# A change to a kernel

A Trainium2 kernel in Tile for eight cores. Each change is traced through the code before it is run; then its result is given, and at the end why.

## The inputs

From the reference program:

~~~python
D_MODEL = 1024
BATCH = 1
SEQ = 1024
DEPTH = 1
N_SB_HEADS = 8
SB_HEAD_DIM = 64
SB_WIDTH = N_SB_HEADS * SB_HEAD_DIM
POOL_WINDOWS = (2, 4, 8, 16)
N_POOL_GROUPS = len(POOL_WINDOWS)
POOL_GROUP_DIM = 128
POOL_WIDTH = N_POOL_GROUPS * POOL_GROUP_DIM
MIX_WIDTH = SB_WIDTH + POOL_WIDTH
IN_PROJ_WIDTH = 3 * SB_WIDTH + POOL_WIDTH
Q_BLOCK = 128
N_EXPERT_GROUPS = 4
EXPERTS_PER_GROUP = 4
N_EXPERTS = N_EXPERT_GROUPS * EXPERTS_PER_GROUP
TOP_K_IN_GROUP = 2
EXPERT_HIDDEN = 512
DEEPNORM_ALPHA = (2.0 * DEPTH) ** 0.25
DEEPNORM_BETA = (8.0 * DEPTH) ** -0.25
LN_EPS = 1e-5
N_MOD = 6
kernel_name = "hybrid_stickbreak_pool_hmoe_deepnorm_adaln"
_drawn_inputs = setup_float32
def setup_float32(seed: int = 0) -> dict:
    key = jax.random.key(0)
    ks = jax.random.split(key, 20)
    f32 = jnp.float32
    n = lambda k, shape, s: jax.random.normal(k, shape, f32) * s
    d = D_MODEL
    w_in = n(ks[4], (DEPTH, d, IN_PROJ_WIDTH), d ** -0.5)
    v_cols = jnp.zeros((IN_PROJ_WIDTH,), f32).at[2 * SB_WIDTH:3 * SB_WIDTH].set(1.0)
    w_in = w_in * (1.0 + (DEEPNORM_BETA - 1.0) * v_cols)
    return {
        "x": n(ks[0], (BATCH, SEQ, d), 1.0),
        "c": n(ks[1], (BATCH, d), 1.0),
        "w_ada": n(ks[2], (DEPTH, d, N_MOD * d), 0.1 * d ** -0.5),
        "b_ada": n(ks[3], (DEPTH, N_MOD * d), 0.01),
        "w_in": w_in,
        "w_pool": n(ks[5], (DEPTH, N_POOL_GROUPS, POOL_GROUP_DIM, POOL_GROUP_DIM), POOL_GROUP_DIM ** -0.5),
        "pool_scale": 1.0 + n(ks[6], (DEPTH, POOL_WIDTH), 0.05),
        "w_out": n(ks[7], (DEPTH, MIX_WIDTH, d), DEEPNORM_BETA * MIX_WIDTH ** -0.5),
        "ln1_g": 1.0 + n(ks[8], (DEPTH, d), 0.02),
        "ln1_b": n(ks[9], (DEPTH, d), 0.02),
        "w_router_group": n(ks[10], (DEPTH, d, N_EXPERT_GROUPS), d ** -0.5),
        "b_router_group": n(ks[11], (DEPTH, N_EXPERT_GROUPS), 0.01),
        "w_router_expert": n(ks[12], (DEPTH, d, N_EXPERTS), d ** -0.5),
        "b_router_expert": n(ks[13], (DEPTH, N_EXPERTS), 0.01),
        "w_gate": n(ks[14], (DEPTH, N_EXPERTS, d, EXPERT_HIDDEN), d ** -0.5),
        "w_up": n(ks[15], (DEPTH, N_EXPERTS, d, EXPERT_HIDDEN), DEEPNORM_BETA * d ** -0.5),
        "w_down": n(ks[16], (DEPTH, N_EXPERTS, EXPERT_HIDDEN, d), DEEPNORM_BETA * EXPERT_HIDDEN ** -0.5),
        "ln2_g": 1.0 + n(ks[17], (DEPTH, d), 0.02),
        "ln2_b": n(ks[18], (DEPTH, d), 0.02),
    }
def setup_float32(seed=0):
    import zlib
    import numpy as np
    out = dict(_drawn_inputs(seed))
    spreads = {}
    factors = {'b_ada': 6.167,
     'pool_scale': 3.402,
     'ln1_g': 24.574,
     'ln1_b': 23.372,
     'b_router_group': 200.0,
     'b_router_expert': 200.0,
     'ln2_g': 23.757,
     'ln2_b': 23.998,
     'w_router_expert': 19.226,
     'w_router_group': 6.523,
     'w_gate': 5.814,
     'w_up': 5.431,
     'w_down': 5.434}
    for name, (base, spread) in spreads.items():
        noise = np.random.default_rng([zlib.crc32(name.encode()), seed]).standard_normal(out[name].shape)
        drawn = base * np.exp(spread * noise) if base else spread * noise
        out[name] = __import__('jax').numpy.asarray(drawn.astype(out[name].dtype))
    for name, factor in factors.items():
        out[name] = (out[name] * factor).astype(out[name].dtype)
    return out
def setup_inputs():
    return {k: jnp.asarray(v).astype(jnp.bfloat16) for k, v in setup_float32(0).items()}
~~~

## The kernel

This version passes the check below.

~~~python
import numpy as np
import concourse.bass as bass
from concourse import mybir
from concourse.libnrt import TRN2_NUM_CORES_PER_NODE, PhysicalAddress, get_dma_mask_from_physical, logical_to_physical_core_id
F32 = mybir.dt.float32
F16 = mybir.dt.float16
BF = mybir.dt.bfloat16
U32 = mybir.dt.uint32
ACT = mybir.ActivationFunctionType
OP = mybir.AluOpType
AX = mybir.AxisListType
ALPHA = 2.0 ** 0.25
EPS = 1e-5
GROUPS = [list(range(8))]
CAP = 40
def _to_rank0(logical, node):
    me = logical_to_physical_core_id(logical, node, trn_type="TRN2")
    dst = logical_to_physical_core_id(logical - logical % 8, node, trn_type="TRN2")
    return me, dst, get_dma_mask_from_physical(me, dst)
def input_shard_spec():
    ax = ("core_a", "core_b", "hbm")
    return {
        "x": (None, ax, None),
        "c": (None, ax),
        "w_ada": (None, ax, None),
    }
def _pool_consts():
    b = np.zeros((4, 128, 3, 128), np.float32)
    for g, w in enumerate((2, 4, 8, 16)):
        for t in range(128):
            for s in range(128):
                if 0 <= t - s < w:
                    b[g, s, 0, t] = 1.0 / w
                    b[g, s, 2, t] = 1.0 / min(t + 1, w)
                if 0 <= t + 128 - s < w:
                    b[g, s, 1, t] = 1.0 / w
            b[g, t, 0, t] -= 1.0
            b[g, t, 2, t] -= 1.0
    return b.astype(np.float16)
def kernel(tc, ins, outs):
    from contextlib import ExitStack
    nc = tc.nc
    V, S, T, G, SY = nc.vector, nc.scalar, nc.tensor, nc.gpsimd, nc.sync
    pid = nc.partition_id()
    idx = np.arange(128)
    poolc = nc.inline_tensor(_pool_consts(), name="poolc")
    tri_np = np.zeros((128, 5, 128), np.float16)
    tri_np[:, 0, :] = -1.0 * (idx[:, None] >= idx[None, :])
    tri_np[:, 1, :] = -1.0
    tri_np[:, 2, :] = np.eye(128)
    tri_np[:, 3, :] = (idx[:, None] <= idx[None, :])
    tri_np[:, 4, :] = -30000.0 * (idx[:, None] >= idx[None, :])
    tric = nc.inline_tensor(tri_np, name="tric")
    eyec = nc.inline_tensor(np.eye(128, dtype=np.float32), name="eyec")
    iotac = nc.inline_tensor(np.tile(np.arange(1, CAP + 1, dtype=np.float16)[None, :], (128, 16)), name="iotac")
    misc_np = np.zeros((128, 16), np.float32)
    misc_np[:, 0:16] = np.arange(16)[None, :]
    miscc = nc.inline_tensor(misc_np, name="miscc")
    with ExitStack() as ctx:
        ep = ctx.enter_context
        cst = ep(tc.tile_pool(name="cst", bufs=1))
        wk = ep(tc.tile_pool(name="wk", bufs=2))
        wka = ep(tc.tile_pool(name="wka", bufs=4))
        big = ep(tc.tile_pool(name="big", bufs=1))
        psA = ep(tc.tile_pool(name="psA", bufs=6, space=bass.MemoryType.PSUM))
        psO = ep(tc.tile_pool(name="psO", bufs=2, space=bass.MemoryType.PSUM))
        def pst(name, shape=(128, 512), dt=F32):
            return psA.tile(list(shape), dt, name=name, tag="a")
        xo = big.tile([128, 1024], BF, name="xo")
        SY.dma_start(out=xo[:], in_=ins["x"][0])
        tri = cst.tile([128, 5, 128], F16, name="tri")
        S.dma_start(out=tri[:], in_=tric[:, :, :])
        cT = cst.tile([128, 1], BF, name="cT")
        S.dma_start(out=cT[:], in_=ins["c"].rearrange("a p -> p a"))
        wada = big.tile([128, 6144], BF, name="wada", tag="sp")
        SY.dma_start(out=wada[:, 0:2048], in_=ins["w_ada"][0, :, 0:2048])
        bad = cst.tile([48, 128], BF, name="bad")
        S.dma_start(out=bad[:], in_=ins["b_ada"].rearrange("a (t p) -> (a t) p", p=128))
        win = big.tile([128, 8, 4, 64], BF, name="win", tag="win")
        wsrc = ins["w_in"][0].rearrange("(k p) (s c) -> p k s c", p=128, c=512)
        for s in range(4):
            SY.dma_start(out=win[:, :, s, :], in_=wsrc[:, :, s, bass.ds(pid * 64, 64)])
        ident16 = tri[:, 2, :]
        idb = cst.tile([128, 128], BF, name="idb")
        G.tensor_copy(idb[:], ident16)
        half = cst.tile([128, 8], F32, name="half")
        G.memset(half[:], -0.5)
        warm = cst.tile([128, 8], F32, name="warm")
        G.memset(warm[:], 1.0)
        G.tensor_tensor(warm[:, 0:1], warm[:, 0:1], half[:, 0:1], OP.pow)
        def stats(srcs, nm, eps):
            s6 = cst.tile([128, len(srcs), 6], F32, name=nm + "s")
            mvx = cst.tile([128, 2], F32, name=nm + "m")
            rr = cst.tile([128, 1], F32, name=nm + "r")
            for h, a in enumerate(srcs):
                V.bn_stats(s6[:, h, :], a)
            V.bn_aggr(mvx[:], s6[:])
            V.tensor_scalar(rr[:], mvx[:, 1:2], eps, None, OP.add)
            G.tensor_tensor(rr[:], rr[:], half[:, 0:1], OP.pow)
            return mvx[:, 0:1], rr[:, 0:1]
        zero = cst.tile([128, 512], F16, name="zero")
        G.memset(zero[:], 0.0)
        hTs = [big.tile([128, 4, CAP, 8], BF, name="hT%d" % x) for x in range(2)]
        mu0, rr0 = stats([xo[:, 0:512], xo[:, 512:1024]], "l0", EPS)
        xn = big.tile([128, 1024], F16, name="xn", tag="xn")
        xT = big.tile([128, 8, 128], F16, name="xT", tag="xT")
        xg = [big.tile([128, 8, 4, 128], F16, name="xg%d" % h, tag="xg%d" % h) for h in range(2)]
        for h in range(2):
            V.tensor_scalar(xn[:, h * 512:(h + 1) * 512], xo[:, h * 512:(h + 1) * 512], mu0, rr0, OP.subtract, OP.mult)
            pt = pst("pt", (128, 4, 128), F16)
            for i in range(4):
                k = h * 4 + i
                T.transpose(pt[:, i, :], xn[:, k * 128:(k + 1) * 128], ident16)
            (S.copy if h else V.tensor_copy)(xT[:, h * 4:(h + 1) * 4], pt[:])
        def keep_warm(n, lhsT, rhs):
            pwm = pst("pwm")
            for i in range(n):
                T.matmul(pwm[:], lhsT, rhs, start=True, stop=True)
        cs = cst.tile([128, 1], F16, name="cs")
        S.activation(cs[:], cT[:], ACT.Silu)
        pbd = pst("pbd", (128, 48), BF)
        T.transpose(pbd[:], bad[:], idb[0:48, 0:48])
        bsc = cst.tile([128, 48], F32, name="bsc")
        V.tensor_scalar(bsc[:], pbd[:], 0.125, None, OP.mult)
        mym = cst.tile([128, 48], F32, name="mym")
        modA = cst.tile([128, 8, 16], F32, name="modA")
        modB = cst.tile([128, 8, 32], F32, name="modB")
        mp = cst.tile([128, 48], F32, name="mp")
        def matvec(t0, t1):
            pm = pst("pm")
            for t in range(t0, t1):
                T.matmul(pm[:, t:t + 1], wada[:, t * 128:(t + 1) * 128], cs[:, 0:1], start=True, stop=True)
            V.tensor_tensor(mym[:, t0:t1], pm[:, t0:t1], bsc[:, t0:t1], OP.add)
        wbot = big.tile([128, 4, 1024], BF, name="wbot")
        wtop = big.tile([128, 4, 1024], BF, name="wtop", tag="wt")
        wpl = cst.tile([64, 8, 128], BF, name="wpl")
        psc = cst.tile([128, 4], BF, name="psc")
        psc32 = cst.tile([128, 4], F32, name="psc32")
        lnr = big.tile([128, 4, 1024], BF, name="lnr")
        bm = cst.tile([128, 3, 128], F16, name="bm")
        wr = cst.tile([128, 8, 20], BF, name="wr")
        br = cst.tile([128, 20], BF, name="br")
        iot = cst.tile([128, 16, CAP], F16, name="iot")
        msc = cst.tile([128, 16], F32, name="msc")
        eye32 = cst.tile([128, 128], F32, name="eye32")
        with tc.collective(replica_groups=GROUPS, shared_outs=[xg[0][:], xg[1][:], modA[:]], sems=3) as cc:
            rA, r0, r1 = cc.sems
            matvec(0, 16)
            keep_warm(9, ident16, tri[:, 0:4, :])
            iA = cc.remote_dma_broadcast_einops(modA[:], mym[:, 0:16], remote_sem=rA, repeat="R p f -> S p R f")
            i0 = cc.remote_dma_broadcast_einops(xg[0][:].rearrange("p r k t -> p r (k t)"), xT[:, 0:4].rearrange("p k t -> p (k t)"), remote_sem=r0, repeat="R p f -> S p R f")
            i1 = cc.remote_dma_broadcast_einops(xg[1][:].rearrange("p r k t -> p r (k t)"), xT[:, 4:8].rearrange("p k t -> p (k t)"), remote_sem=r1, repeat="R p f -> S p R f")
            cc.wait_inc(rA, iA, acquire=[modA[:]])
            for t in (wada[0:1, 2048:2049], wbot[0:1, 0, 0:1], wtop[:, 0, 0:1], lnr[:, :, 0:1], wpl[0:1, 0, 0:1], bm[0:1, 0, 0:1], psc[0:1, 0:1], wr[0:1, 0, 0:5], br[0:1, 0:5], iot[0:1, 0, 0:1], msc[0:1, 0:1], eye32[0:1, 0:1]):
                src = modA[0:t.shape[0], 0, 0:1]
                if t.shape[-1] == 5:
                    src = modA[0:1, 0, 0:5]
                if len(t.shape) == 3:
                    src = modA[:, 0, 0:4].unsqueeze(2)
                V.tensor_copy(t, src)
            SY.dma_start(out=wada[:, 2048:], in_=ins["w_ada"][0, :, 2048:])
            SY.dma_start(out=bm[:], in_=poolc[bass.ds(pid // 2, 1), :, :, :].rearrange("o p a b -> p (o a) b"))
            SY.dma_start(out=wpl[:], in_=ins["w_pool"][0].rearrange("g (h c) e -> c (g h) e", c=64))
            SY.dma_start(out=psc[:], in_=ins["pool_scale"].rearrange("a (g e) -> e (a g)", e=128))
            SY.dma_start(out=wbot[:], in_=ins["w_out"][0, 512:1024, :].rearrange("(g p) n -> p g n", p=128))
            for r in range(8):
                SY.dma_start(out=wtop[16 * r:16 * r + 16], in_=ins["w_out"][0, 64 * r:64 * r + 64, :].rearrange("(h q) n -> q h n", q=16))
            V.tensor_reduce(mp[:, 0:16], modA[:].rearrange("p r t -> p t r"), AX.X, OP.add)
            cc.wait_inc(r0, i0, acquire=[xg[0][:]])
            cc.wait_inc(r1, i1, acquire=[xg[1][:]])
        V.tensor_scalar(mp[:, 8:16], mp[:, 8:16], 1.0, None, OP.add)
        sh16 = cst.tile([128, 8], F16, name="sh16")
        V.tensor_copy(sh16[:], mp[:, 0:8])
        sc1 = mp[:, 8:16]
        ws = big.tile([128, 8, 256], F16, name="ws", tag="ws")
        for k in range(8):
            if k % 3 < 2:
                V.tensor_scalar(ws[:, k], win[:, k].rearrange("p s c -> p (s c)"), sc1[:, k:k + 1], None, OP.mult)
            else:
                S.activation(ws[:, k], win[:, k].rearrange("p s c -> p (s c)"), ACT.Copy, scale=sc1[:, k:k + 1])
        pb = pst("pb")
        for j in range(2):
            for k in range(8):
                T.matmul(pb[:, j:j + 1], win[:, k, 2 * j:2 * j + 2, :].rearrange("p s c -> p (s c)"), sh16[:, k:k + 1], start=(k == 0), stop=(k == 7))
        bqk = cst.tile([128, 2], F32, name="bqk")
        V.tensor_copy(bqk[:], pb[:, 0:2])
        S.activation(warm[:, 1:2], warm[:, 0:1], ACT.Softplus)
        qT = big.tile([128, 1024], F16, name="qT")
        G.memset(qT[64:128], 0.0)
        kT = big.tile([128, 1024], F16, name="kT")
        G.memset(kT[64:128], 0.0)
        pq = [pst("pq%d" % h) for h in range(2)]
        for kh in range(2):
            for h in range(2):
                for i in range(4):
                    k = kh * 4 + i
                    T.matmul(pq[h][:], ws[:, k, 0:128], xg[kh][:, 4 * h:4 * h + 4, i, :], start=(k == 0), stop=(k == 7))
        for h in range(2):
            V.tensor_scalar(qT[0:64, h * 512:(h + 1) * 512], pq[h][0:64], bqk[0:64, 0:1], 0.125, OP.add, OP.mult)
            S.activation(kT[0:64, h * 512:(h + 1) * 512], pq[h][64:128], ACT.Identity, bias=bqk[64:128, 0:1])
        vp = big.tile([128, 8, 128], F16, name="vp")
        vpT = big.tile([128, 1024], F16, name="vpT")
        def proj_vp(h):
            pv = pst("pv")
            for k in range(8):
                T.matmul(pv[:], ws[:, k, 128:256], xg[k // 4][:, 4 * h:4 * h + 4, k % 4, :], start=(k == 0), stop=(k == 7))
            V.tensor_scalar(vpT[:, h * 512:(h + 1) * 512], pv[:], bqk[:, 1:2], None, OP.add)
        def turn_vp(h):
            pt = pst("ptv", (128, 4, 128), F16)
            for i in range(4):
                T.transpose(pt[:, i, :], vpT[:, h * 512 + i * 128:h * 512 + (i + 1) * 128], ident16)
            V.tensor_copy(vp[:, h * 4:(h + 1) * 4, :], pt[:])
        spt = big.tile([128, 4608], F16, name="spt", tag="sp")
        sst = big.tile([128, 3584], F16, name="sst", tag="ss")
        offs, n0 = {}, 0
        for h in range(2):
            for kb in range(4 * h + 4):
                offs[kb, h] = n0 - max(kb * 128, h * 512)
                n0 += (h + 1) * 512 - max(kb * 128, h * 512)
        offs2, n0 = {}, 0
        for h in range(2):
            for kb in range(4 * h + 3):
                a = max((kb + 1) * 128, h * 512)
                offs2[kb, h] = n0 - a
                n0 += (h + 1) * 512 - a
        def sp(kb, h, a, e):
            o = offs[kb, h]
            return spt[:, o + a:o + e]
        def ss(kb, h, a, e):
            o = offs2[kb, h]
            return sst[:, o + a:o + e]
        def rng(kb, h):
            lo = kb * 128
            return lo, max(lo, h * 512), (h + 1) * 512
        def logits(pz, kb, h, last):
            lo, a, e = rng(kb, h)
            o = h * 512
            dg = lo >= h * 512
            T.matmul(pz[:, a - o:], kT[:, lo:lo + 128], qT[:, a:e], start=True, stop=(last and not dg))
            if dg:
                T.matmul(pz[:, a - o:a - o + 128], ident16, tri[:, 4, :], start=False, stop=last)
        def soft(h, kbs):
            for kb in kbs:
                lo, a, e = rng(kb, h)
                pz = pst("pz")
                logits(pz, kb, h, True)
                S.activation(sp(kb, h, a, e), pz[:, a - h * 512:], ACT.Softplus)
                if kb > 0:
                    if lo >= h * 512:
                        V.tensor_copy(ss(kb - 1, h, a, a + 128), sp(kb, h, a, a + 128))
                        if a + 128 < e:
                            V.tensor_tensor(ss(kb - 1, h, a + 128, e), ss(kb, h, a + 128, e), sp(kb, h, a + 128, e), OP.add)
                    else:
                        V.tensor_tensor(ss(kb - 1, h, a, e), ss(kb, h, a, e), sp(kb, h, a, e), OP.add)
        po = [psO.tile([128, 512], F32, name="po%d" % h, tag="o") for h in range(2)]
        def weights(h, kb):
            o = h * 512
            lo, a, e = rng(kb, h)
            pz = pst("pz2")
            logits(pz, kb, h, False)
            a2 = a + 128 if lo >= o else a
            T.matmul(pz[:, a - o:], tri[:, 0, :], sp(kb, h, a, e), start=False, stop=(a2 >= e))
            if a2 < e:
                T.matmul(pz[:, a2 - o:], tri[:, 1, :], ss(kb, h, a2, e), start=False, stop=True)
            at = wka.tile([128, 512], F16, name="at")
            S.activation(at[:, a - o:], pz[:, a - o:], ACT.Exp)
            return h, kb, at
        def values(h, kb, at):
            o = h * 512
            lo, a, e = rng(kb, h)
            T.matmul(po[h][:, a - o:], vp[:, kb, :], at[:, a - o:], start=(kb == 0), stop=(kb == 4 * h + 3))
        snd = big.tile([64, 8, 128], F16, name="snd", tag="xT")
        sndp = big.tile([64, 8, 128], F16, name="sndp")
        def pool(h):
            pp = pst("pp")
            for i in range(4):
                b = h * 4 + i
                o = pp[0:64, i * 128:(i + 1) * 128]
                if b == 0:
                    T.matmul(o, vp[:, 0, 64:128], bm[:, 2, :], start=True, stop=True)
                else:
                    T.matmul(o, vp[:, b, 64:128], bm[:, 0, :], start=True, stop=False)
                    T.matmul(o, vp[:, b - 1, 64:128], bm[:, 1, :], start=False, stop=True)
            V.tensor_copy(sndp[:, h * 4:(h + 1) * 4].rearrange("p s t -> p (s t)"), pp[0:64])
        wg = big.tile([128, 2, 8, 512], BF, name="wg", tag="wg")
        wu = big.tile([128, 2, 8, 512], BF, name="wu")
        wd = big.tile([128, 2, 4, 1024], BF, name="wd")
        SY.dma_start(out=wr[:, :, 0:4], in_=ins["w_router_group"][0].rearrange("(k p) n -> p k n", p=128))
        SY.dma_start(out=wr[:, :, 4:20], in_=ins["w_router_expert"][0].rearrange("(k p) n -> p k n", p=128))
        SY.dma_start(out=br[:, 0:4], in_=ins["b_router_group"][0:1, :].to_broadcast([128, 4]))
        SY.dma_start(out=br[:, 4:20], in_=ins["b_router_expert"][0:1, :].to_broadcast([128, 16]))
        SY.dma_start(out=iot[:].rearrange("p a b -> p (a b)"), in_=iotac[:, :])
        SY.dma_start(out=msc[:], in_=miscc[:, :])
        SY.dma_start(out=eye32[:], in_=eyec[:, :])
        for t in (wg[0:1, 0, 0, 0:1], wu[0:1, 0, 0, 0:1], wd[0:1, 0, 0, 0:1]):
            V.tensor_copy(t, modA[0:1, 0, 0:1])
        for j, n in enumerate(("ln1_g", "ln1_b", "ln2_g", "ln2_b")):
            SY.dma_start(out=lnr[:, j, :], in_=ins[n][0:1, :].to_broadcast([128, 1024]))
        def load_expert(x):
            SY.dma_start(out=wg[:, x], in_=ins["w_gate"][0, bass.ds(pid + 8 * x, 1)].rearrange("o (k p) n -> p (o k) n", p=128))
            SY.dma_start(out=wu[:, x], in_=ins["w_up"][0, bass.ds(pid + 8 * x, 1)].rearrange("o (k p) n -> p (o k) n", p=128))
            SY.dma_start(out=wd[:, x], in_=ins["w_down"][0, bass.ds(pid + 8 * x, 1)].rearrange("o (k p) n -> p (o k) n", p=128))
        load_expert(0)
        G.tensor_copy(psc32[:], psc[:])
        soft(0, (3, 2, 1, 0))
        proj_vp(0)
        with tc.collective(replica_groups=GROUPS, shared_outs=[modB[:]], sems=1) as cc:
            (rB,) = cc.sems
            matvec(16, 48)
            iB = cc.remote_dma_broadcast_einops(modB[:], mym[:, 16:48], remote_sem=rB, repeat="R p f -> S p R f")
            cc.wait_inc(rB, iB, acquire=[modB[:]])
        soft(1, (7, 6, 5, 4))
        turn_vp(0)
        proj_vp(1)
        soft(1, (3, 2))
        turn_vp(1)
        soft(1, (1, 0))
        for n in (4, 2):
            G.tensor_tensor(modB[:, 0:n], modB[:, 0:n], modB[:, n:2 * n], OP.add)
        G.tensor_tensor(mp[:, 16:48], modB[:, 0], modB[:, 1], OP.add)
        G.tensor_scalar(mp[:, 16:24], mp[:, 16:24], 1.0, None, OP.add)
        G.tensor_scalar(mp[:, 32:48], mp[:, 32:48], 1.0, None, OP.add)
        gt1, sh2, sc2, gt2 = [mp[:, 8 * s:8 * s + 8] for s in (2, 3, 4, 5)]
        grow = big.tile([128, 2, 1024], F16, name="grow")
        g16 = cst.tile([128, 16], F16, name="g16")
        G.tensor_scalar(g16[:, 0:8], gt1, 1.0 / ALPHA, None, OP.mult)
        G.tensor_scalar(g16[:, 8:16], gt2, 1.0 / ALPHA, None, OP.mult)
        def build_grow(j):
            for h in range(2):
                pg = pst("pg")
                for i in range(4):
                    k = j * 8 + h * 4 + i
                    T.matmul(pg[:, i * 128:(i + 1) * 128], g16[:, k:k + 1].to_broadcast([128, 128]), ident16, start=True, stop=True)
                V.tensor_copy(grow[:, j, h * 512:(h + 1) * 512], pg[:])
        wbg = big.tile([128, 4, 1024], F16, name="wbg", tag="wbg")
        wtg = big.tile([128, 4, 1024], F16, name="wtg")
        wr32 = cst.tile([128, 8, 20], F32, name="wr32")
        wrm = cst.tile([128, 8, 24], F32, name="wrm")
        brr = cst.tile([128, 24], F32, name="brr")
        csum = cst.tile([128, 24], F32, name="csum")
        hl = cst.tile([128, 2, 16], F16, name="hl")
        G.memset(wrm[:], 0.0)
        G.memset(brr[:], -3.0e38)
        G.memset(csum[:], 0.0)
        def build_router():
            V.tensor_copy(wr32[:], wr[:])
            V.tensor_tensor(wrm[:, :, 0:4], wr32[:, :, 0:4], sc2.unsqueeze(2).to_broadcast([128, 8, 4]), OP.mult)
            V.tensor_tensor(wrm[:, :, 8:24], wr32[:, :, 4:20], sc2.unsqueeze(2).to_broadcast([128, 8, 16]), OP.mult)
            G.tensor_copy(hl[0:1, 0, 0:1], rcv[0:1, 0, 0:1])
            G.tensor_copy(hl[:, 0], mp[:, 24:40])
            G.tensor_tensor(hl[:, 1], mp[:, 24:40], hl[:, 0], OP.subtract)
            pbr = pst("pbr", (128, 64))
            for j in range(2):
                for u in range(2):
                    for k in range(8):
                        T.matmul(pbr[:, 32 * j:32 * j + 20], hl[:, u, 8 * j + k:8 * j + k + 1].to_broadcast([128, 128]), wr[:, k, :], start=(u == 0 and k == 0), stop=(u == 1 and k == 7))
            V.tensor_tensor(brr[:, 0:4], pbr[:, 0:4], br[:, 0:4], OP.add)
            V.tensor_tensor(brr[:, 8:24], pbr[:, 4:20], br[:, 4:20], OP.add)
            V.tensor_copy(csum[:, 0:4], pbr[:, 32:36])
            V.tensor_copy(csum[:, 8:24], pbr[:, 36:52])
        todo = [(h, kb) for h in range(2) for kb in range(4 * h + 4)]
        queue = []
        for n, (h, kb) in enumerate(todo):
            queue.append(weights(h, kb))
            if n == 1:
                pool(0)
                pool(1)
            if n == 3:
                rcvp = big.tile([64, 8, 128], F16, name="rcvp")
                with tc.collective(replica_groups=GROUPS, shared_outs=[rcvp[:]], sems=1) as cc:
                    (recv,) = cc.sems
                    inc = cc.remote_dma_broadcast_einops(rcvp[:], sndp[:], remote_sem=recv, rearrange="R p S f -> S p R f")
                    cc.wait_inc(recv, inc, acquire=[rcvp[:]])
            if n == 4:
                build_grow(0)
                V.tensor_tensor(wbg[:], wbot[:], grow[:, 0:1, :].to_broadcast([128, 4, 1024]), OP.mult)
                V.tensor_tensor(wtg[:], wtop[:], grow[:, 0:1, :].to_broadcast([128, 4, 1024]), OP.mult)
            if len(queue) > 2:
                values(*queue.pop(0))
        while queue:
            values(*queue.pop(0))
        S.copy(snd[:, 0:4].rearrange("p s t -> p (s t)"), po[0][0:64])
        V.tensor_copy(snd[:, 4:6].rearrange("p s t -> p (s t)"), po[1][0:64, 0:256])
        S.copy(snd[:, 6:8].rearrange("p s t -> p (s t)"), po[1][0:64, 256:512])
        rcv = big.tile([128, 4, 128], F16, name="rcv")
        with tc.collective(replica_groups=GROUPS, shared_outs=[rcv[:]], sems=1) as cc:
            (recv,) = cc.sems
            inc = cc.remote_dma_broadcast_einops(rcv[:], snd[:], remote_sem=recv, rearrange="R (h q) S f -> S (R q) h f", sizes={"q": 16})
            cc.wait_inc(recv, inc, acquire=[rcv[:]])
        for t in (wg[0:1, 1, 0, 0:1], wu[0:1, 1, 0, 0:1], wd[0:1, 1, 0, 0:1]):
            G.tensor_copy(t, rcv[0:1, 0, 0:1])
        load_expert(1)
        pmt = pst("pmt", (128, 4, 128))
        mT = big.tile([128, 4, 128], F16, name="mT")
        for g in range(4):
            for u in range(2):
                T.matmul(pmt[:, g, :], wpl[:, 2 * g + u, :], rcvp[:, 2 * g + u, :], start=(u == 0), stop=(u == 1))
        for g in range(4):
            S.activation(mT[:, g, :], pmt[:, g, :], ACT.Copy, scale=psc32[:, g:g + 1])
        pmix = [pst("pmix") for h in range(2)]
        for h in range(2):
            sl = slice(h * 512, (h + 1) * 512)
            T.matmul(pmix[h][:], idb[:], xo[:, sl], start=True, stop=False)
            for g in range(4):
                T.matmul(pmix[h][:], mT[:, g, :], wbg[:, g, sl], start=False, stop=False)
        for h in range(2):
            sl = slice(h * 512, (h + 1) * 512)
            for r in range(4):
                T.matmul(pmix[h][:], rcv[:, r, :], wtg[:, r, sl], start=False, stop=(r == 3))
        build_router()
        mu, rr = stats([pmix[0][:], pmix[1][:]], "l1", EPS / ALPHA ** 2)
        x1 = big.tile([128, 1024], F32, name="x1", tag="win")
        for h in range(2):
            sl = slice(h * 512, (h + 1) * 512)
            V.scalar_tensor_tensor(x1[:, sl], pmix[h][:], mu, lnr[:, 0, sl], OP.subtract, OP.mult)
            V.scalar_tensor_tensor(x1[:, sl], x1[:, sl], rr, lnr[:, 1, sl], OP.mult, OP.add)
        xnT = big.tile([128, 8, 128], F32, name="xnT", tag="ws")
        pl = psO.tile([128, 512], F32, name="pl", tag="o")
        for h in range(2):
            sl = slice(h * 512, (h + 1) * 512)
            pt = pst("ptr", (128, 4, 128))
            for i in range(4):
                k = h * 4 + i
                T.transpose(pt[:, i, :], x1[:, k * 128:(k + 1) * 128], eye32[:])
            S.copy(xnT[:, h * 4:(h + 1) * 4], pt[:])
            for i in range(4):
                k = h * 4 + i
                T.matmul(pl[:, 0:24], xnT[:, k, :], wrm[:, k, :], start=(k == 0), stop=(k == 7))
        mu2, rr2 = stats([x1[:, 0:512], x1[:, 512:1024]], "l2", EPS)
        xn16 = big.tile([128, 1024], F16, name="xn16", tag="xn")
        nmr = cst.tile([128, 1], F32, name="nmr")
        V.scalar_tensor_tensor(nmr[:], mu2, -1.0, rr2, OP.mult, OP.mult)
        for h in range(2):
            sl = slice(h * 512, (h + 1) * 512)
            S.activation(xn16[:, sl], x1[:, sl], ACT.Identity, bias=nmr[:], scale=rr2)
        lgt = cst.tile([128, 24], F32, name="lgt")
        lg = cst.tile([128, 24], F32, name="lg")
        V.scalar_tensor_tensor(lgt[:], csum[:], nmr[:, 0:1], brr[:], OP.mult, OP.add)
        V.scalar_tensor_tensor(lg[:], pl[:, 0:24], rr2, lgt[:], OP.mult, OP.add)
        gm = cst.tile([128, 4], F32, name="gm")
        gs = cst.tile([128, 8], F32, name="gs")
        g8 = lg[:, 0:8]
        gv = cst.tile([128, 8], F32, name="gv")
        gi = cst.tile([128, 8], U32, name="gi")
        V.max(gv[:], g8)
        V.max_index(gi[:], gv[:], g8)
        V.tensor_scalar(gs[:, 1:2], gv[:, 0:1], -1.0, None, OP.mult)
        S.activation(gm[:], lg[:, 0:4], ACT.Exp, bias=gs[:, 1:2], accum_out=gs[:, 2:3])
        gif = cst.tile([128, 8], F32, name="gif")
        V.tensor_copy(gif[:], gi[:])
        pen = cst.tile([128, 4], F32, name="pen")
        V.tensor_scalar(pen[:], msc[:, 0:4], gif[:, 0:1], -3.0e38, OP.not_equal, OP.mult)
        em = cst.tile([128, 16], F32, name="em")
        V.tensor_tensor(em[:].rearrange("p (g j) -> p g j", g=4), lg[:, 8:24].rearrange("p (g j) -> p g j", g=4), pen[:].unsqueeze(2).to_broadcast([128, 4, 4]), OP.add)
        ev = cst.tile([128, 8], F32, name="ev")
        ei = cst.tile([128, 8], U32, name="ei")
        V.max(ev[:], em[:])
        V.max_index(ei[:], ev[:], em[:])
        eif = cst.tile([128, 8], F32, name="eif")
        V.tensor_copy(eif[:], ei[:])
        c1 = cst.tile([128, 16], F32, name="c1")
        c2 = cst.tile([128, 16], F32, name="c2")
        sel = cst.tile([128, 16], F16, name="sel")
        V.tensor_scalar(c1[:], msc[:, 0:16], eif[:, 0:1], None, OP.is_equal)
        V.tensor_scalar(c2[:], msc[:, 0:16], eif[:, 1:2], None, OP.is_equal)
        V.tensor_tensor(sel[:], c1[:], c2[:], OP.add)
        prk = pst("prk", (128, 32))
        T.matmul(prk[:, 0:16], tri[:, 3, :], sel[:], start=True, stop=True)
        T.matmul(prk[:, 16:32], tri[:, 1, :], sel[:], start=True, stop=True)
        rk = cst.tile([128, 16], F16, name="rk")
        V.tensor_tensor(rk[:], prk[:, 0:16], sel[:], OP.mult)
        oh = big.tile([128, 16, CAP], F16, name="oh")
        for x in range(2):
            V.tensor_tensor(oh[:, 8 * x:8 * x + 8], iot[:, 0:8], rk[:, 8 * x:8 * x + 8].unsqueeze(2).to_broadcast([128, 8, CAP]), OP.is_equal)
        eyex = cst.tile([128, 128], F32, name="eyex")
        G.tensor_copy(eyex[:, 0:1], lg[:, 0:1])
        G.tensor_copy(eyex[:], eye32[:])
        pc = [psO.tile([128, 512], F32, name="pc%d" % h, tag="o") for h in range(2)]
        for h in range(2):
            T.matmul(pc[h][:], eyex[:], x1[:, h * 512:(h + 1) * 512], start=True, stop=False)
        eSt = big.tile([128, 2, 8, 8, CAP], BF, name="eS", tag="wt")
        eS = [eSt[:, x] for x in range(2)]
        eR = [big.tile([128, 8, 8, CAP], BF, name="eR%d" % x, tag="xg%d" % x) for x in range(2)]
        NS = 8 * CAP
        GR = ((0, 16, 0), (16, 16, 0), (24, 8, 64))
        yr = big.tile([128, 2, 3, 1024], BF, name="yr", tag="sp")
        cnt = cst.tile([1, 16], F32, name="cnt")
        cga = cst.tile([1, 8, 16], F32, name="cga")
        V.tensor_scalar(cnt[:], prk[0:1, 16:32], -1.0, None, OP.mult)
        with tc.collective(replica_groups=GROUPS, shared_outs=[cga[:], eR[0][:], eR[1][:]], sems=3) as cc:
            incs = []
            inc = cc.remote_dma_broadcast_einops(cga[:], cnt[:], remote_sem=cc.sems[2], repeat="R p f -> S p R f")
            cc.wait_inc(cc.sems[2], inc, acquire=[cga[:]])
            for x in range(2):
                for k in range(8):
                    pe = pst("pe", (128, 8, CAP))
                    T.matmul(pe[:], xn16[:, k * 128:(k + 1) * 128], oh[:, 8 * x:8 * x + 8, :], start=True, stop=True)
                    if k % 2:
                        V.tensor_scalar(eSt[:, x, :, k, :], pe[:], sc2[:, k:k + 1], sh2[:, k:k + 1], OP.mult, OP.add)
                    else:
                        S.activation(eSt[:, x, :, k, :], pe[:], ACT.Identity, bias=sh2[:, k:k + 1], scale=sc2[:, k:k + 1])
                incs.append(cc.remote_dma_broadcast_einops(eR[x][:].rearrange("p r k j -> p r (k j)"), eSt[:, x].rearrange("p r k j -> p r (k j)"), remote_sem=cc.sems[x], rearrange="R p S f -> S p R f"))
            for x in range(2):
                cc.wait_inc(cc.sems[x], incs[x], acquire=[eR[x][:]])
        wm = cst.tile([1, 16], F32, name="wm")
        wf = cst.tile([1, 4], F32, name="wf")
        wi = cst.tile([1, 4], U32, name="wi")
        V.tensor_reduce(wm[:], cga[:].rearrange("p r e -> p e r"), AX.X, OP.max)
        V.tensor_scalar(wf[:, 0:2], wm[:].rearrange("p (x s) -> p x s", x=2)[:, :, bass.ds(pid, 1)].rearrange("p x o -> p (x o)"), 1.0, float(CAP), OP.max, OP.min)
        V.tensor_scalar(wf[:, 2:4], wf[:, 0:2], 32.5, 510.0, OP.is_gt, OP.mult)
        V.tensor_scalar(wf[:, 2:4], wf[:, 2:4], 2.0, None, OP.add)
        V.tensor_copy(wi[:], wf[:])
        shp = {}
        for x in range(2):
            why = "clamped on the vector engine"
            w = nc.values_load(wi[0:1, x:x + 1], engines=[mybir.EngineType.PE], min_val=1, max_val=CAP, skip_runtime_bounds_check_because=why)
            w3 = nc.values_load(wi[0:1, 2 + x:3 + x], engines=[mybir.EngineType.PE], min_val=2, max_val=512, skip_runtime_bounds_check_because=why)
            shp[x] = [T.shape_register(3 * x + i) for i in range(3)]
            T.move_shape(shp[x], [[(1, w), (CAP, 8)], [(1, w), (8 * CAP, 8)], [(1, w3)]])
        d2 = cst.tile([128, 4], F32, name="d2")
        V.tensor_tensor(d2[:, 0:1], ev[:, 1:2], ev[:, 0:1], OP.subtract)
        S.activation(d2[:, 1:2], d2[:, 0:1], ACT.Exp)
        V.tensor_scalar(d2[:, 2:3], d2[:, 1:2], 1.0, gs[:, 2:3], OP.add, OP.mult)
        w12 = cst.tile([128, 2], F32, name="w12")
        V.reciprocal(w12[:, 0:1], d2[:, 2:3])
        V.tensor_tensor(w12[:, 1:2], w12[:, 0:1], d2[:, 1:2], OP.mult)
        wsel = cst.tile([128, 16], F16, name="wsel")
        V.tensor_scalar(c1[:], c1[:], w12[:, 0:1], None, OP.mult)
        V.scalar_tensor_tensor(wsel[:], c2[:], w12[:, 1:2], c1[:], OP.mult, OP.add)
        ohw = big.tile([128, 2, CAP, 8], F16, name="ohw")
        for x in range(2):
            G.tensor_tensor(ohw[:, x].rearrange("p j s -> p s j"), oh[:, 8 * x:8 * x + 8], wsel[:, 8 * x:8 * x + 8].unsqueeze(2).to_broadcast([128, 8, CAP]), OP.mult)
        build_grow(1)
        WT = big.tile([128, 2, 3, 128], F16, name="WT")
        with tc.collective(replica_groups=GROUPS, shared_outs=[yr[:]], sems=6) as cc:
            incs = []
            for x in range(2):
                hT = hTs[x]
                rt = shp[x]
                for m in range(4):
                    pgt = pst("pgt", (128, 8, CAP))
                    pup = pst("pup", (128, 8, CAP))
                    S.copy(pgt[:].rearrange("p r j -> p (r j)"), zero[:, 0:NS])
                    V.memset(pup[:], 0.0)
                    for k in range(8):
                        T.matmul(pgt[:].shape_from_register(rt[0]), wg[:, x, k, m * 128:(m + 1) * 128], eR[x][:, :, k, :].shape_from_register(rt[1]), start=(k == 0), stop=(k == 7))
                    for k in range(8):
                        T.matmul(pup[:].shape_from_register(rt[0]), wu[:, x, k, m * 128:(m + 1) * 128], eR[x][:, :, k, :].shape_from_register(rt[1]), start=(k == 0), stop=(k == 7))
                    sg = wk.tile([128, 8, CAP], F32, name="sg")
                    S.activation(sg[:], pgt[:], ACT.Silu)
                    V.tensor_tensor(hT[:, m].rearrange("p j r -> p r j"), sg[:], pup[:], OP.mult)
                for g, (j0, q, p0) in enumerate(GR):
                    rows = slice(p0, 128)
                    ye = wk.tile([128, 1024], BF, name="ye%d" % g)
                    for h in range(2):
                        py = pst("py")
                        fp = (lambda a: a.shape_from_register(rt[2])) if g == 2 else (lambda a: a)
                        if g == 2:
                            S.copy(py[:], zero[:])
                        for m in range(4):
                            T.matmul(fp(py[:]), hT[:, m, j0:j0 + 16, :].rearrange("p j r -> p (j r)"), fp(wd[:, x, m, h * 512:(h + 1) * 512]), start=(m == 0), stop=(m == 3))
                        V.tensor_tensor(ye[rows, h * 512:(h + 1) * 512], py[rows], grow[rows, 1, h * 512:(h + 1) * 512], OP.mult)
                    incs.append(cc.remote_dma_broadcast_einops(yr[rows, x, g, :], ye[rows, :], remote_sem=cc.sems[x * 3 + g], rearrange="R (q S) f -> S (q R) f", sizes={"q": q}))
                    pw = pst("pwt", (128, 128), F16)
                    T.transpose(pw[:], ohw[:, x, j0:j0 + 16, :].rearrange("p j s -> p (j s)"), ident16)
                    S.copy(WT[rows, x, g, :], pw[rows])
            for i in range(6):
                cc.wait_inc(cc.sems[i], incs[i], acquire=[yr[GR[i % 3][2]:, i // 3, i % 3, :]])
        for x in range(2):
            for g in range(3):
                rows = slice(GR[g][2], 128)
                for h in range(2):
                    sl = slice(h * 512, (h + 1) * 512)
                    T.matmul(pc[h][:], WT[rows, x, g, :], yr[rows, x, g, sl], start=False, stop=(x == 1 and g == 2))
        mu3, rr3 = stats([pc[0][:], pc[1][:]], "l3", EPS / ALPHA ** 2)
        nm3 = cst.tile([128, 1], F32, name="nm3")
        V.scalar_tensor_tensor(nm3[:], mu3, -1.0, rr3, OP.mult, OP.mult)
        ob = big.tile([128, 2, 512], BF, name="ob")
        t2 = big.tile([128, 2, 512], F16, name="t2", tag="ss")
        for h in range(2):
            sl = slice(h * 512, (h + 1) * 512)
            S.activation(t2[:, h], pc[h][:], ACT.Identity, bias=nm3[:], scale=rr3)
            V.tensor_tensor(t2[:, h], t2[:, h], lnr[:, 2, sl], OP.mult)
            V.tensor_tensor(ob[:, h], t2[:, h], lnr[:, 3, sl], OP.add)
        oa = big.tile([128, 2, 8, 512], BF, name="oa", tag="wg")
        node = TRN2_NUM_CORES_PER_NODE
        same = all(_to_rank0(k, 0) == _to_rank0(k, 1) for k in range(node))
        with tc.collective(replica_groups=GROUPS, shared_outs=[oa[:]], sems=2) as cc:
            for arm in tc.SwitchCoreId([mybir.EngineType.Pool, mybir.EngineType.SP], n=node if same else 4 * node):
                r = arm.logical % 8
                first = arm.logical - r
                me, dst, mask = _to_rank0(arm.logical, arm.node_id_4)
                pa = PhysicalAddress.from_phys(dst)
                for h in range(2):
                    cc.remote_dma(oa[:, h, r, :], ob[:, h, :], remote_sem=cc.sems[h], pid=pa.pnc, routing_id=pa.rid, dma_engine_mask=mask)
                if r == 0:
                    total = sum(bin(_to_rank0(first + k, arm.node_id_4)[2]).count("1") for k in range(8))
                    for h in range(2):
                        cc.wait_inc(cc.sems[h], total, acquire=[oa[:, h]])
                        SY.dma_start(out=outs[0][0, :, h * 512:(h + 1) * 512].rearrange("(r p) f -> p r f", p=128), in_=oa[:, h])
~~~

## The check

Each version is built for the chip and then run in the instruction-level simulator with its race detector on. The run must end, and the outputs must be finite and agree with the reference within bounds. A version can fail by a data race, a semaphore race, a deadlock, NaN or inf, wrong values, a read of memory that it has not written, or a refusal by the build. The simulator fills memory that was never written with NaN and refuses most reads of bytes that still belong to an earlier tile. Tile gives a tile its slot at its first write; tiles of one tag take their slots in the order in which the code first writes them, while other ready work may be reordered; a deadlock over slots is found when the kernel is built.

## Change 1, to the kernel above

~~~diff
--- before.py
+++ after.py
@@ -239,11 +239,14 @@
             T.matmul(pz[:, a - o:], kT[:, lo:lo + 128], qT[:, a:e], start=True, stop=(last and not dg))
             if dg:
                 T.matmul(pz[:, a - o:a - o + 128], ident16, tri[:, 4, :], start=False, stop=last)
+        look = cst.tile([1, 1], F32, name="look")
         def soft(h, kbs):
             for kb in kbs:
                 lo, a, e = rng(kb, h)
                 pz = pst("pz")
                 logits(pz, kb, h, True)
+                if h == 0:
+                    V.tensor_copy(look[:], pz[0:1, 511:512])
                 S.activation(sp(kb, h, a, e), pz[:, a - h * 512:], ACT.Softplus)
                 if kb > 0:
                     if lo >= h * 512:
@@ -292,15 +295,13 @@
         SY.dma_start(out=iot[:].rearrange("p a b -> p (a b)"), in_=iotac[:, :])
         SY.dma_start(out=msc[:], in_=miscc[:, :])
         SY.dma_start(out=eye32[:], in_=eyec[:, :])
-        for t in (wg[0:1, 0, 0, 0:1], wu[0:1, 0, 0, 0:1], wd[0:1, 0, 0, 0:1]):
-            V.tensor_copy(t, modA[0:1, 0, 0:1])
         for j, n in enumerate(("ln1_g", "ln1_b", "ln2_g", "ln2_b")):
             SY.dma_start(out=lnr[:, j, :], in_=ins[n][0:1, :].to_broadcast([128, 1024]))
-        def load_expert(x):
-            SY.dma_start(out=wg[:, x], in_=ins["w_gate"][0, bass.ds(pid + 8 * x, 1)].rearrange("o (k p) n -> p (o k) n", p=128))
-            SY.dma_start(out=wu[:, x], in_=ins["w_up"][0, bass.ds(pid + 8 * x, 1)].rearrange("o (k p) n -> p (o k) n", p=128))
-            SY.dma_start(out=wd[:, x], in_=ins["w_down"][0, bass.ds(pid + 8 * x, 1)].rearrange("o (k p) n -> p (o k) n", p=128))
-        load_expert(0)
+        loads = [(w, n, x) for x in range(2) for w, n in ((wg, "w_gate"), (wu, "w_up"), (wd, "w_down"))]
+        def load_expert(lo, hi, after):
+            for w, n, x in loads[lo:hi]:
+                G.tensor_copy(w[0:1, x, 0, 0:1], after)
+                SY.dma_start(out=w[:, x], in_=ins[n][0, bass.ds(pid + 8 * x, 1)].rearrange("o (k p) n -> p (o k) n", p=128))
         G.tensor_copy(psc32[:], psc[:])
         soft(0, (3, 2, 1, 0))
         proj_vp(0)
@@ -339,6 +340,8 @@
         brr = cst.tile([128, 24], F32, name="brr")
         csum = cst.tile([128, 24], F32, name="csum")
         hl = cst.tile([128, 2, 16], F16, name="hl")
+        pbs = cst.tile([128, 52], F32, name="pbs")
+        wrh = cst.tile([128, 2, 8, 24], F16, name="wrh")
         G.memset(wrm[:], 0.0)
         G.memset(brr[:], -3.0e38)
         G.memset(csum[:], 0.0)
@@ -346,6 +349,8 @@
             V.tensor_copy(wr32[:], wr[:])
             V.tensor_tensor(wrm[:, :, 0:4], wr32[:, :, 0:4], sc2.unsqueeze(2).to_broadcast([128, 8, 4]), OP.mult)
             V.tensor_tensor(wrm[:, :, 8:24], wr32[:, :, 4:20], sc2.unsqueeze(2).to_broadcast([128, 8, 16]), OP.mult)
+            V.tensor_copy(wrh[:, 0], wrm[:])
+            V.tensor_tensor(wrh[:, 1], wrm[:], wrh[:, 0], OP.subtract)
             G.tensor_copy(hl[0:1, 0, 0:1], rcv[0:1, 0, 0:1])
             G.tensor_copy(hl[:, 0], mp[:, 24:40])
             G.tensor_tensor(hl[:, 1], mp[:, 24:40], hl[:, 0], OP.subtract)
@@ -354,10 +359,11 @@
                 for u in range(2):
                     for k in range(8):
                         T.matmul(pbr[:, 32 * j:32 * j + 20], hl[:, u, 8 * j + k:8 * j + k + 1].to_broadcast([128, 128]), wr[:, k, :], start=(u == 0 and k == 0), stop=(u == 1 and k == 7))
-            V.tensor_tensor(brr[:, 0:4], pbr[:, 0:4], br[:, 0:4], OP.add)
-            V.tensor_tensor(brr[:, 8:24], pbr[:, 4:20], br[:, 4:20], OP.add)
-            V.tensor_copy(csum[:, 0:4], pbr[:, 32:36])
-            V.tensor_copy(csum[:, 8:24], pbr[:, 36:52])
+            S.copy(pbs[:], pbr[:, 0:52])
+            G.tensor_tensor(brr[:, 0:4], pbs[:, 0:4], br[:, 0:4], OP.add)
+            G.tensor_tensor(brr[:, 8:24], pbs[:, 4:20], br[:, 4:20], OP.add)
+            G.tensor_copy(csum[:, 0:4], pbs[:, 32:36])
+            G.tensor_copy(csum[:, 8:24], pbs[:, 36:52])
         todo = [(h, kb) for h in range(2) for kb in range(4 * h + 4)]
         queue = []
         for n, (h, kb) in enumerate(todo):
@@ -371,6 +377,7 @@
                     (recv,) = cc.sems
                     inc = cc.remote_dma_broadcast_einops(rcvp[:], sndp[:], remote_sem=recv, rearrange="R p S f -> S p R f")
                     cc.wait_inc(recv, inc, acquire=[rcvp[:]])
+                load_expert(0, 2, rcvp[0:1, 0, 0:1])
             if n == 4:
                 build_grow(0)
                 V.tensor_tensor(wbg[:], wbot[:], grow[:, 0:1, :].to_broadcast([128, 4, 1024]), OP.mult)
@@ -387,9 +394,7 @@
             (recv,) = cc.sems
             inc = cc.remote_dma_broadcast_einops(rcv[:], snd[:], remote_sem=recv, rearrange="R (h q) S f -> S (R q) h f", sizes={"q": 16})
             cc.wait_inc(recv, inc, acquire=[rcv[:]])
-        for t in (wg[0:1, 1, 0, 0:1], wu[0:1, 1, 0, 0:1], wd[0:1, 1, 0, 0:1]):
-            G.tensor_copy(t, rcv[0:1, 0, 0:1])
-        load_expert(1)
+        load_expert(2, 6, rcv[0:1, 0, 0:1])
         pmt = pst("pmt", (128, 4, 128))
         mT = big.tile([128, 4, 128], F16, name="mT")
         for g in range(4):
@@ -414,19 +419,26 @@
             sl = slice(h * 512, (h + 1) * 512)
             V.scalar_tensor_tensor(x1[:, sl], pmix[h][:], mu, lnr[:, 0, sl], OP.subtract, OP.mult)
             V.scalar_tensor_tensor(x1[:, sl], x1[:, sl], rr, lnr[:, 1, sl], OP.mult, OP.add)
-        xnT = big.tile([128, 8, 128], F32, name="xnT", tag="ws")
+        xnT = big.tile([128, 2, 8, 128], F16, name="xnT", tag="ws")
         pl = psO.tile([128, 512], F32, name="pl", tag="o")
-        for h in range(2):
-            sl = slice(h * 512, (h + 1) * 512)
+        ptx = []
+        for h in range(2):
             pt = pst("ptr", (128, 4, 128))
+            ptx.append(pt)
             for i in range(4):
                 k = h * 4 + i
                 T.transpose(pt[:, i, :], x1[:, k * 128:(k + 1) * 128], eye32[:])
-            S.copy(xnT[:, h * 4:(h + 1) * 4], pt[:])
+            S.copy(xnT[:, 0, h * 4:(h + 1) * 4], pt[:])
             for i in range(4):
                 k = h * 4 + i
-                T.matmul(pl[:, 0:24], xnT[:, k, :], wrm[:, k, :], start=(k == 0), stop=(k == 7))
+                for u in range(2):
+                    T.matmul(pl[:, 0:24], xnT[:, 0, k, :], wrh[:, u, k, :], start=(k == 0 and u == 0), stop=False)
         mu2, rr2 = stats([x1[:, 0:512], x1[:, 512:1024]], "l2", EPS)
+        for h in range(2):
+            V.tensor_tensor(xnT[:, 1, h * 4:(h + 1) * 4], ptx[h][:], xnT[:, 0, h * 4:(h + 1) * 4], OP.subtract)
+            for i in range(4):
+                k = h * 4 + i
+                T.matmul(pl[:, 0:24], xnT[:, 1, k, :], wrh[:, 0, k, :], start=False, stop=(k == 7))
         xn16 = big.tile([128, 1024], F16, name="xn16", tag="xn")
         nmr = cst.tile([128, 1], F32, name="nmr")
         V.scalar_tensor_tensor(nmr[:], mu2, -1.0, rr2, OP.mult, OP.mult)
@@ -472,12 +484,6 @@
         oh = big.tile([128, 16, CAP], F16, name="oh")
         for x in range(2):
             V.tensor_tensor(oh[:, 8 * x:8 * x + 8], iot[:, 0:8], rk[:, 8 * x:8 * x + 8].unsqueeze(2).to_broadcast([128, 8, CAP]), OP.is_equal)
-        eyex = cst.tile([128, 128], F32, name="eyex")
-        G.tensor_copy(eyex[:, 0:1], lg[:, 0:1])
-        G.tensor_copy(eyex[:], eye32[:])
-        pc = [psO.tile([128, 512], F32, name="pc%d" % h, tag="o") for h in range(2)]
-        for h in range(2):
-            T.matmul(pc[h][:], eyex[:], x1[:, h * 512:(h + 1) * 512], start=True, stop=False)
         eSt = big.tile([128, 2, 8, 8, CAP], BF, name="eS", tag="wt")
         eS = [eSt[:, x] for x in range(2)]
         eR = [big.tile([128, 8, 8, CAP], BF, name="eR%d" % x, tag="xg%d" % x) for x in range(2)]
@@ -491,32 +497,44 @@
             incs = []
             inc = cc.remote_dma_broadcast_einops(cga[:], cnt[:], remote_sem=cc.sems[2], repeat="R p f -> S p R f")
             cc.wait_inc(cc.sems[2], inc, acquire=[cga[:]])
+            with tc.manual_schedule(engines={mybir.EngineType.DVE}):
+                for x in range(2):
+                    if x == 1:
+                        wm = cst.tile([1, 16], F32, name="wm")
+                        wf = cst.tile([1, 4], F32, name="wf")
+                        wi = cst.tile([1, 4], U32, name="wi")
+                        V.tensor_reduce(wm[:], cga[:].rearrange("p r e -> p e r"), AX.X, OP.max)
+                        V.tensor_scalar(wf[:, 0:2], wm[:].rearrange("p (x s) -> p x s", x=2)[:, :, bass.ds(pid, 1)].rearrange("p x o -> p (x o)"), 1.0, float(CAP), OP.max, OP.min)
+                        V.tensor_scalar(wf[:, 2:4], wf[:, 0:2], 32.5, 510.0, OP.is_gt, OP.mult)
+                        V.tensor_scalar(wf[:, 2:4], wf[:, 2:4], 2.0, None, OP.add)
+                        V.tensor_copy(wi[:], wf[:])
+                    for k in range(8):
+                        pe = pst("pe", (128, 8, CAP))
+                        T.matmul(pe[:], xn16[:, k * 128:(k + 1) * 128], oh[:, 8 * x:8 * x + 8, :], start=True, stop=True)
+                        if k % 2:
+                            V.tensor_scalar(eSt[:, x, :, k, :], pe[:], sc2[:, k:k + 1], sh2[:, k:k + 1], OP.mult, OP.add)
+                        else:
+                            S.activation(eSt[:, x, :, k, :], pe[:], ACT.Identity, bias=sh2[:, k:k + 1], scale=sc2[:, k:k + 1])
+                    incs.append(cc.remote_dma_broadcast_einops(eR[x][:].rearrange("p r k j -> p r (k j)"), eSt[:, x].rearrange("p r k j -> p r (k j)"), remote_sem=cc.sems[x], rearrange="R p S f -> S p R f"))
+            shp = {}
             for x in range(2):
-                for k in range(8):
-                    pe = pst("pe", (128, 8, CAP))
-                    T.matmul(pe[:], xn16[:, k * 128:(k + 1) * 128], oh[:, 8 * x:8 * x + 8, :], start=True, stop=True)
-                    if k % 2:
-                        V.tensor_scalar(eSt[:, x, :, k, :], pe[:], sc2[:, k:k + 1], sh2[:, k:k + 1], OP.mult, OP.add)
-                    else:
-                        S.activation(eSt[:, x, :, k, :], pe[:], ACT.Identity, bias=sh2[:, k:k + 1], scale=sc2[:, k:k + 1])
-                incs.append(cc.remote_dma_broadcast_einops(eR[x][:].rearrange("p r k j -> p r (k j)"), eSt[:, x].rearrange("p r k j -> p r (k j)"), remote_sem=cc.sems[x], rearrange="R p S f -> S p R f"))
+                why = "clamped on the vector engine"
+                w = nc.values_load(wi[0:1, x:x + 1], engines=[mybir.EngineType.PE], min_val=1, max_val=CAP, skip_runtime_bounds_check_because=why)
+                w3 = nc.values_load(wi[0:1, 2 + x:3 + x], engines=[mybir.EngineType.PE], min_val=2, max_val=512, skip_runtime_bounds_check_because=why)
+                shp[x] = [T.shape_register(3 * x + i) for i in range(3)]
+                T.move_shape(shp[x], [[(1, w), (CAP, 8)], [(1, w), (8 * CAP, 8)], [(1, w3)]])
             for x in range(2):
                 cc.wait_inc(cc.sems[x], incs[x], acquire=[eR[x][:]])
-        wm = cst.tile([1, 16], F32, name="wm")
-        wf = cst.tile([1, 4], F32, name="wf")
-        wi = cst.tile([1, 4], U32, name="wi")
-        V.tensor_reduce(wm[:], cga[:].rearrange("p r e -> p e r"), AX.X, OP.max)
-        V.tensor_scalar(wf[:, 0:2], wm[:].rearrange("p (x s) -> p x s", x=2)[:, :, bass.ds(pid, 1)].rearrange("p x o -> p (x o)"), 1.0, float(CAP), OP.max, OP.min)
-        V.tensor_scalar(wf[:, 2:4], wf[:, 0:2], 32.5, 510.0, OP.is_gt, OP.mult)
-        V.tensor_scalar(wf[:, 2:4], wf[:, 2:4], 2.0, None, OP.add)
-        V.tensor_copy(wi[:], wf[:])
-        shp = {}
-        for x in range(2):
-            why = "clamped on the vector engine"
-            w = nc.values_load(wi[0:1, x:x + 1], engines=[mybir.EngineType.PE], min_val=1, max_val=CAP, skip_runtime_bounds_check_because=why)
-            w3 = nc.values_load(wi[0:1, 2 + x:3 + x], engines=[mybir.EngineType.PE], min_val=2, max_val=512, skip_runtime_bounds_check_because=why)
-            shp[x] = [T.shape_register(3 * x + i) for i in range(3)]
-            T.move_shape(shp[x], [[(1, w), (CAP, 8)], [(1, w), (8 * CAP, 8)], [(1, w3)]])
+        xhl = big.tile([128, 2, 1024], F16, name="xhl", tag="wbg")
+        G.tensor_copy(xhl[:, 0], x1[:])
+        G.tensor_tensor(xhl[:, 1], x1[:], xhl[:, 0], OP.subtract)
+        eyex = cst.tile([128, 128], F16, name="eyex")
+        V.tensor_copy(eyex[:, 0:1], eSt[:, 1, 0, 7, 0:1])
+        V.tensor_copy(eyex[:], ident16)
+        pc = [psO.tile([128, 512], F32, name="pc%d" % h, tag="o") for h in range(2)]
+        for h in range(2):
+            for u in range(2):
+                T.matmul(pc[h][:], eyex[:], xhl[:, u, h * 512:(h + 1) * 512], start=(u == 0), stop=False)
         d2 = cst.tile([128, 4], F32, name="d2")
         V.tensor_tensor(d2[:, 0:1], ev[:, 1:2], ev[:, 0:1], OP.subtract)
         S.activation(d2[:, 1:2], d2[:, 0:1], ACT.Exp)
~~~

### Trace

1. The diff, hunk by hunk.
 - Hunk 1: new `look` [1,1] F32 in `cst`. `soft` with `h == 0` copies `pz[0:1, 511:512]` into it on VectorE.
 - Hunk 2: the three VectorE touches of `wg`, `wu`, `wd` and `load_expert(0)` go. `loads` is a list of six (tile, name, x), and `load_expert(lo, hi, after)` touches on GpSimd, then loads on `SY`.
 - Hunk 3: new `pbs` [128,52] F32 and `wrh` [128,2,8,24] F16 in `cst`.
 - Hunk 4: `wrh` is filled with the high and low halves of `wrm`.
 - Hunk 5: four VectorE reads of `pbr` become one `S.copy(pbs[:], pbr[:, 0:52])` plus four GpSimd instructions on `pbs`.
 - Hunks 6 and 7: `load_expert(0, 2, rcvp...)` at n == 3; `load_expert(2, 6, rcv...)` after the value exchange.
 - Hunk 8: `xnT` becomes F16 [128,2,8,128] (tag "ws"), `ptx` keeps two PSUM tiles, and the router product has three terms.
 - Hunks 9 and 10: the FP32 residual product goes; `xhl` (tag "wbg"), an F16 `eyex` and a later `pc` replace it. The count reduction moves inside a `manual_schedule` on VectorE, between the x = 0 and x = 1 dispatches.

2. `look`. For h = 0, kb = 3: lo = 384, a = 384, e = 512, and `logits` writes `pz[:, 384:512]`, so column 511 is written. For kb = 0 it writes 0:512. Every trip writes column 511 before the copy. ScalarE and VectorE both read that bank, which the Trainium skill's PSUM page calls a collision if simultaneous; Tile orders two engines on one bank. `look` is rewritten only by VectorE and never read. Closed by `T.matmul(pz[:, a - o:], ...)` with e = 512.

3. Expert loads. Does every slice still arrive before use? `loads` in order is wg0, wu0, wd0, wg1, wu1, wd1. `[0:2]` gives wg0 and wu0; `[2:6]` gives the other four. All six are issued before the expert loop. The touch `G.tensor_copy(w[0:1, x, 0, 0:1], after)` is SBUF to SBUF, shape [1,1] on both sides, F16 to BF, legal on GpSimd. `rcvp[0:1, 0, 0:1]` is read after `cc.wait_inc(recv, inc, acquire=[rcvp[:]])`, and `rcv` likewise. The DMA overwriting the touched element is a write after a write on one tile, which Tile tracks. The loop names `w, n, x` are local to the function, so the outer `n` of the `todo` loop survives.

4. `wrh`. `wrm` is zeroed whole by `G.memset(wrm[:], 0.0)`, then columns 0:4 and 8:24 are written, so the full copy into `wrh[:, 0]` reads written bytes, and `wrh[:, 1]` is the F16 remainder. The padding columns 4:8 are zeros in both halves.

5. `pbr`. Which columns does it hold when `S.copy` runs?
 The tile is `pst("pbr", (128, 64))`. The only writers are `T.matmul(pbr[:, 32 * j:32 * j + 20], ...)`, and the moving operand `wr[:, k, :]` has 20 columns.
 - j = 0, u = 0, k = 0: columns 0:20, start=True. The trips up to u = 1, k = 7 add to the same 0:20.
 - j = 1, u = 0, k = 0: columns 32:52, start=True. Its last trip also ends on 32:52.
 Written columns: 0..19 and 32..51. No memset or zero copy touches this tile.
 The removed reads were `pbr[:, 0:4]`, `pbr[:, 4:20]`, `pbr[:, 32:36]` and `pbr[:, 36:52]`: exactly the written columns.
 The new read is `pbr[:, 0:52]`, one run that includes columns 20..31, 12 FP32 values or 48 bytes in each of 128 partitions.

6. Could those 48 bytes count as written through `start=True`? The Trainium skill's PSUM page states that the first matmul of a group clears written bits over the bank and leaves data not written by the matmul as it was. A clear is therefore not a write of columns 20..31, and the j = 1 group starting in the same bank adds only 32:52.
 Could the slot be fresh? Tag "a" has 6 slots, and by this point `pst` has served dozens of tiles, among them full-bank ones such as `pg`, `pz2` and `pmix`. Columns 20..31 of whichever slot `pbr` takes hold an earlier tile's data. In a slot never used they would be NaN fill instead.
 Does it matter that the GpSimd lines use only `pbs[:, 0:4]`, `4:20`, `32:36` and `36:52`? The values at 20..31 never reach an output, so no wrong value follows. The read itself is the offence: the check refuses such a read of bytes that still belong to an earlier tile. The expert loop shows the contrast: `S.copy(pgt[:]..., zero[:, 0:NS])` fills a partly written PSUM tile before a full read of it. Nothing does so for `pbr`. This is met on every core and every schedule.

7. Router product. `xnT` holds 2*8*128*2 = 4096 bytes, equal to `ws` at 8*256*2, so tag "ws" does not grow. The group on `pl[:, 0:24]` has start only at h = 0, i = 0, u = 0; the low-half terms use start=False, and stop falls at k = 7 of the last. All operands are F16. `ptx` keeps two of six slots until the VectorE subtract, and that subtract needs only `pt` and `xnT[:, 0]`, so no cycle arises. The VectorE subtract takes one PSUM input (`ptx[h]`), which is legal.

8. `manual_schedule`. Can VectorE in program order block itself? Between x = 0 and x = 1 the reduce needs `cga`, which needs every core's `cnt`. `cnt` is written before the collective and sent before either dispatch, so no core's `cnt` waits on another core's dispatch. PE's `values_load` needs `wi`, which follows the reduce and the x = 0 evacuations, not the x = 1 ones. With 6 "a" slots, the x = 1 `pe` matmuls may stall behind the reduce but not circularly.

9. Residual. `xhl` takes 2*1024*2 = 4096 bytes in the 8192-byte "wbg" slot, whose last readers are the `pmix` matmuls, done before `x1` exists. `eyex[:, 0:1]` reads `eSt[:, 1, 0, 7, 0:1]`, written by VectorE for k = 7. The `pc` group opens at u = 0 and closes at x == 1 and g == 2 as before. `pc` takes the "o" slots after `po` and `pl`, in code order. High plus low F16 of `x1` keeps about 22 bits, so no value fault appears here.

10. Space: `cst` gains `look`, 208 bytes of `pbs` and 768 of `wrh` per partition; `eyex` gives back 256. Growth is small.

11. Weighing. Loads, router split, residual and reordering all close. The one fault is `S.copy(pbs[:], pbr[:, 0:52])`, which sweeps over columns 20..31 that no matmul wrote and that carry an earlier tile's bytes. It does not depend on the schedule. The forecast is that the run is refused at this read.

Verdict before the run: it reads memory that it has not written, or goes out of bounds (chance of passing: 5 in 100).

### Result

The version read memory that it had not written, or went out of bounds.

~~~text
concourse.bass_interp.WorkerFailure: Worker process crashed during simulation: 1 (exit code 1), 2 (exit code 1), 3 (exit code 1), 4 (exit code 1), 5 (exit code 1), 6 (exit code 1), 7 (exit code 1), 8 (exit code 1)
Worker 1 raised RuntimeError: Attempt to read data for psum tensor pbr_682 (id: 47) accessed memory that's potentially conflicting with
- pg_555 (line 68, id: 35)
(The other workers' errors are in this exception's `raised`, and on stderr.)
~~~

## Trying a fix

Steps 5 and 6 of the trace already found this fault. The message's `pbr_682` is the `pbr` tile that `S.copy(pbs[:], pbr[:, 0:52])` reads whole, and `pg_555` is a `pg` tile of `build_grow` that earlier held the slot, so columns 20..31 are still its bytes. The read has to be split into 0:20 and 32:52.

~~~diff
--- before.py
+++ after.py
@@ -360,5 +360,6 @@
                     for k in range(8):
                         T.matmul(pbr[:, 32 * j:32 * j + 20], hl[:, u, 8 * j + k:8 * j + k + 1].to_broadcast([128, 128]), wr[:, k, :], start=(u == 0 and k == 0), stop=(u == 1 and k == 7))
-            S.copy(pbs[:], pbr[:, 0:52])
+            S.copy(pbs[:, 0:20], pbr[:, 0:20])
+            S.copy(pbs[:, 32:52], pbr[:, 32:52])
             G.tensor_tensor(brr[:, 0:4], pbs[:, 0:4], br[:, 0:4], OP.add)
             G.tensor_tensor(brr[:, 8:24], pbs[:, 4:20], br[:, 4:20], OP.add)
~~~

Both copies now read only columns that the `pbr` matmuls wrote, and the four GpSimd lines read 0:4, 4:20, 32:36 and 36:52 of `pbs`, all written. No tile grows; one ScalarE instruction is added. The risk is a second fault behind this one: the `manual_schedule` on VectorE, the slots of tag "a" with `ptx` held, or the shape registers loaded inside the collective. The trace closed these, so a pass is likely. Chance of passing: 85 in 100.

The patched version passed the check.

The pass confirms that the gap was the fault and that no second one stood behind it; no run tested the other hunks alone, and none was on a chip. The patch cures the read and gives up one part of the merge: two ScalarE copies instead of one. Two phrases are false: "reads whole", since `pbr` has 64 columns and the copy read 52, and "has to be split", since zeroing the gap first would also do.

## Why change 1 failed

The deciding rule is the check's own: most reads of bytes that still belong to an earlier tile are refused, a copy's like this one among them, whether or not a later line uses them. Before the change, the four narrow reads of `pbr` stepped over the gap.

Only the checker objects: the stale columns land in `pbs[:, 20:32]`, which no GpSimd line reads. ScalarE copies each element separately, so by the code a chip's outputs would be unaffected (not run).

The trace in hindsight. The forecast was right, and steps 5 and 6 decided it; their counts hold when recounted. Step 6 left the earlier owner of the bytes open, and the message settles it as a `build_grow` tile.

Step 10's figures hold too: `pbs` 52 × 4 = 208, `wrh` 2 × 8 × 24 × 2 = 768, `eyex` 512 down to 256.

The patched version keeps the lines judged in steps 2, 3, 4, 7, 8 and 9, and it passed, which supports those closings in the simulator.

To carry over. When several narrow reads of a PSUM tile are merged into one contiguous copy, list the columns that any instruction has written in the tile and compare them with the copied range: a gap that nothing wrote holds an earlier tile's bytes or the fill, and the check refuses such a copy's read of an earlier tile's bytes even if no later line uses them.
